# A change to a kernel

A Trainium2 kernel in raw Bass for eight cores. Each change is traced through the code before it is run; then its result is given, and at the end why.

## The inputs

From the reference program:

~~~python
D_MODEL = 1024
BATCH = 2
SEQ = 8192
DEPTH = 1
GRID_W = 64
HEAD_DIM = 64
A_Q_HEADS = 8
A_KV_HEADS = 2
A_GROUP = A_Q_HEADS // A_KV_HEADS
A_WIDTH = A_Q_HEADS * HEAD_DIM
B_HEADS = 4
B_V_DIM = 2 * HEAD_DIM
B_WIDTH = B_HEADS * B_V_DIM
ROPE_THETA = 10000.0
AXIAL_THETA = 10000.0
Q_BLOCK = 128
NORM_EPS = 1e-6
D_FF = -(-8 * D_MODEL // (3 * 256)) * 256
SPLIT_SIZES = (
    A_Q_HEADS * HEAD_DIM,
    A_KV_HEADS * HEAD_DIM,
    A_KV_HEADS * HEAD_DIM,
    B_HEADS * 2 * HEAD_DIM,
    B_HEADS * 2 * HEAD_DIM,
    B_HEADS * B_V_DIM,
    D_MODEL,
    D_MODEL,
)
IN_WIDTH = sum(SPLIT_SIZES)
def setup_inputs(seed: int = 0) -> dict:
    key = jax.random.key(seed)
    ks = jax.random.split(key, 20)
    def nrm(k, shape, scale):
        return jax.random.normal(k, shape, jnp.float32) * scale
    def gain(k, shape):
        return 1.0 + 0.02 * jax.random.normal(k, shape, jnp.float32)
    return {
        "x": nrm(ks[0], (BATCH, SEQ, D_MODEL), 1.0),
        "norm_mix": gain(ks[1], (DEPTH, D_MODEL)),
        "w_in": nrm(ks[2], (DEPTH, D_MODEL, IN_WIDTH), D_MODEL ** -0.5),
        "q_norm_a": gain(ks[3], (DEPTH, HEAD_DIM)),
        "k_norm_a": gain(ks[4], (DEPTH, HEAD_DIM)),
        "lambda_q1": nrm(ks[5], (DEPTH, HEAD_DIM), 0.1),
        "lambda_k1": nrm(ks[6], (DEPTH, HEAD_DIM), 0.1),
        "lambda_q2": nrm(ks[7], (DEPTH, HEAD_DIM), 0.1),
        "lambda_k2": nrm(ks[8], (DEPTH, HEAD_DIM), 0.1),
        "subln_b": gain(ks[9], (DEPTH, B_V_DIM)),
        "w_proj_a": nrm(ks[10], (DEPTH, A_WIDTH, D_MODEL), A_WIDTH ** -0.5),
        "w_proj_b": nrm(ks[11], (DEPTH, B_WIDTH, D_MODEL), B_WIDTH ** -0.5),
        "w_out": nrm(ks[12], (DEPTH, D_MODEL, D_MODEL), D_MODEL ** -0.5),
        "norm_ffn": gain(ks[13], (DEPTH, D_MODEL)),
        "w_gate_ffn": nrm(ks[14], (DEPTH, D_MODEL, D_FF), D_MODEL ** -0.5),
        "w_up_ffn": nrm(ks[15], (DEPTH, D_MODEL, D_FF), D_MODEL ** -0.5),
        "w_down_ffn": nrm(ks[16], (DEPTH, D_FF, D_MODEL), D_FF ** -0.5),
        "norm_final": gain(ks[17], (D_MODEL,)),
    }
~~~

## The kernel

This version passes the check below. Parts that the changes do not touch are left out, as marked.

~~~python
import math
from collections import namedtuple
from contextlib import ExitStack
import numpy as np
import concourse.bass as bass
import concourse.mybir as mybir
from concourse.bass_utils import run_bass_kernel_spmd
F32 = mybir.dt.float32
BF16 = mybir.dt.bfloat16
AF = mybir.ActivationFunctionType
ALU = mybir.AluOpType
AX = mybir.AxisListType
S = 8192
D = 1024
# ... lines 15 to 18 left out
NVEC = 3 * 1024 + 2 * 64 + 256
# ... lines 20 to 29 left out
def bc_mid(ap2d, h):
    (ps, pn), (s, n) = ap2d.ap
    return bass.AP(ap2d.tensor, ap2d.offset, [[ps, pn], [0, h], [s, n]])
def bc_last(ap2d, n):
    (ps, pn), (s, h) = ap2d.ap
    return bass.AP(ap2d.tensor, ap2d.offset, [[ps, pn], [s, h], [0, n]])
def bc_heads(ap3d, h):
    (ps, pn), (s0, n0), (s1, n1) = ap3d.ap
    return bass.AP(ap3d.tensor, ap3d.offset, [[ps, pn], [s0, n0], [0, h], [s1, n1]])
def heads(ap, h):
    return ap.rearrange("p (h d) -> p h d", h=h)
def wview(w, p=128):
    return w.ap().rearrange("(c p) n -> p c n", p=p)
# ... lines 43 to 45 left out
    def put(self, name, shape, dt):
        n = 4 if dt == F32 else 2
        for k in shape[1:]:
            n *= k
        t = self.nc.alloc_sbuf_tensor_at(name, shape, dt, offset=self.off)
        self.off += (n + 63) // 64 * 64
        assert self.off <= SBUF_END, (name, self.off)
        return t
    def many(self, k, name, shape, dt):
        return [self.put(f"{name}{i}", shape, dt) for i in range(k)]
def Sems(nc, es, prefix, names):
    return namedtuple("Sems", names)(*[es.enter_context(nc.semaphore(prefix + n)) for n in names.split()])
def build_program():
    nc = bass.Bass("TRN2", target_bir_lowering=False)
    def din(name, shape, dt=F32):
        return nc.dram_tensor(name, shape, dt, kind="ExternalInput")
    x_all = din("x_all", [S, D])
    tab_all = din("tab_all", [S, 256])
    w_kva = din("w_kva", [D, 256])
    w_kvb = din("w_kvb", [D, 1024])
    w_q = din("w_q", [D, 1024])
    w_g = din("w_g", [D, 2048])
    w_pa = din("w_pa", [512, D])
    w_pb = din("w_pb", [512, D])
    w_out = din("w_out", [D, D])
    w_gate = din("w_gate", [D, DFF])
# ... lines 72 to 77 stand in the diff
    kT_scr = nc.dram_tensor("kT_scr", [128, 5 * S], BF16, kind="Internal")
    vA_scr = nc.dram_tensor("vA_scr", [128, 64 * 130], BF16, kind="Internal")
    vB_scr = nc.dram_tensor("vB_scr", [128, 64 * 512], BF16, kind="Internal")
    xT_scr = nc.dram_tensor("xT_scr", [S, D], BF16, kind="Internal")
    g_scr = nc.dram_tensor("g_scr", [NOWN, 2048], BF16, kind="Internal")
    lA_scr = nc.dram_tensor("lA_scr", [16, 4 * 512], F32, kind="Internal")
    lB_scr = nc.dram_tensor("lB_scr", [16, 5 * 512], F32, kind="Internal")
    r_scr = nc.dram_tensor("r_scr", [32, 1024], F32, kind="Internal")
    ss_scr = nc.dram_tensor("ss_scr", [16, 512], F32, kind="Internal")
    rs_scr = nc.dram_tensor("rs_scr", [16, 512], F32, kind="Internal")
    wpa_scr = nc.dram_tensor("wpa_scr", [128, 4 * D], BF16, kind="Internal")
    wpb_scr = nc.dram_tensor("wpb_scr", [128, 4 * D], BF16, kind="Internal")
    wout_scr = nc.dram_tensor("wout_scr", [128, 8 * D], BF16, kind="Internal")
    wgate_scr = [nc.dram_tensor(f"wgate_scr{i}", [128, 8 * WIDTH[i]], BF16, kind="Internal") for i in range(6)]
    wup_scr = [nc.dram_tensor(f"wup_scr{i}", [128, 8 * WIDTH[i]], BF16, kind="Internal") for i in range(6)]
    wdown_scr = nc.dram_tensor("wdown_scr", [128, 22 * D], BF16, kind="Internal")
    x2_scr = nc.dram_tensor("x2_scr", [NOWN, D], F32, kind="Internal")
    with ExitStack() as es:
        es.enter_context(nc.allow_low_precision("bf16 matmul operands, fp32 accumulation"))
        PS = [es.enter_context(nc.psum_tensor(f"ps{i}", [128, 1024], F32)) for i in range(4)]
        m = SbufMap(nc, SBUF_FIRST)
        vec_b = m.put("vec_b", [128, NVEC], F32)
        ident_f = m.put("ident_f", [128, 128], F32)
        ident = m.put("ident_b", [128, 128], BF16)
        ones_f = m.put("ones_f", [128, 128], F32)
        ones_b = m.put("ones_b", [128, 128], BF16)
        eps_t = m.put("eps_t", [128, 1], F32)
# ... lines 105 to 114 stand in the diff
        gk_b = vec_b[:, 3136:3200]
        neglam_col = cst[:, 4:5]
        gcol = cst[:, 5:6]
        eps_col = eps_t[:, 0:1]
        qT_all = U1
        h2T = U1
        oaT = U2[:, 0:4 * NOWN].rearrange("p (h n) -> p h n", h=4)
        obT = U2[:, 4 * NOWN:8 * NOWN].rearrange("p (h n) -> p h n", h=4)
# ... lines 123 to 132 stand in the diff
        def const_dve(dve):
            dve.memset(ones_f[:], 1.0)
            dve.memset(ones_b[:], 1.0)
            dve.memset(eps_t[:], EPS)
            dve.wait_ge(c.idin, 16)
            dve.tensor_copy(ident[:], ident_f[:]).then_inc(c.ident, 1)
        def const_lam_dve(dve):
            dve.wait_ge(c.loaded, 32)
            dve.tensor_tensor(out=lam_w[:, 0:64], in0=vec_b[:, 3200:3264], in1=vec_b[:, 3264:3328], op=ALU.mult)
            dve.tensor_tensor(out=lam_w[:, 64:128], in0=vec_b[:, 3328:3392], in1=vec_b[:, 3392:3456], op=ALU.mult).then_inc(c.dve, 1)
            dve.wait_ge(c.dve, 1)
            dve.tensor_reduce(out=cst[:, 0:2], in_=lam_w[:].rearrange("p (a n) -> p a n", a=2), axis=AX.X, op=ALU.add).then_inc(c.dve, 1)
        def const_lam2_dve(dve):
            dve.wait_ge(c.act, 1)
            dve.tensor_tensor(out=cst[:, 4:5], in0=cst[:, 3:4], in1=cst[:, 2:3], op=ALU.subtract).then_inc(c.dve, 1)
            dve.wait_ge(c.dve, 3)
            dve.tensor_scalar(out=cst[:, 4:5], in0=cst[:, 4:5], scalar1=-LAMBDA_INIT, scalar2=None, op0=ALU.add)
            dve.tensor_scalar(out=cst[:, 5:6], in0=cst[:, 5:6], scalar1=1.0 - LAMBDA_INIT, scalar2=None, op0=ALU.mult).then_inc(c.dve, 1)
# ... lines 151 to 156 left out
        k_xt = m.many(4, "xt", [128, D], F32)
        k_junk = m.put("xjunk", [128, D], BF16)
        k_xg = m.many(3, "xg", [128, D], BF16)
        k_xT = m.many(4, "xT", [128, 8, 128], BF16)
# ... lines 161 to 166 left out
        k_zA = m.many(2, "zA", [128, 4, 128], F32)
        k_kg = m.put("kg", [128, 4, 128], F32)
        k_u1 = m.put("u1", [128, 512], F32)
        k_u2 = m.put("u2", [128, 512], F32)
        k_sqA = m.put("sqA", [128, 512], F32)
# ... lines 172 to 178 left out
        Wg = m.put("Wg", [128, 8, 2048], BF16)
        k_hs = m.put("hs", [128, 24], F32)
        q_hs = m.put("q_hs", [128, 24], F32)
        k_ss = m.put("xss", [128, 64], F32)
        k_ln = m.put("xln", [128, 4], F32)
        gx = m.put("gx", [128, 128], F32)
        xTo = [U2[:, i * 1024:(i + 1) * 1024].rearrange("p (c n) -> p c n", c=8) for i in range(4)]
        kstA = [U2[:, 6144 + i * 512:6656 + i * 512] for i in range(2)]
        k_postA = [U2[:, 7168 + i * 512:7680 + i * 512].rearrange("p (t c) -> p t c", t=4) for i in range(2)]
        WkvA = U2[:, 4096:6144].rearrange("p (c n) -> p c n", c=8)
        WkvB = U2[:, 8192:16384].rearrange("p (c n) -> p c n", c=8)
        Wq = U2[:, 16384:24576].rearrange("p (c n) -> p c n", c=8)
        q_Z = PS[0]
        pT_ap = PS[1][:, 0:512].bitcast(BF16)
        k_z = [PS[1][:, 512:768], PS[3][:, 512:768]]
        q_G = [PS[2][:, 0:512], PS[2][:, 512:1024]]
        pQT_ap = PS[3][:, 0:512].bitcast(BF16)
        pKT_ap = PS[3][:, 0:256].bitcast(BF16)
# ... lines 197 to 208 stand in the diff
        def xT_place(t):
            if t % 4 == 0:
                return xTo[t // 4 % 4], kxw[t // 4 % 4], t // 16
            n = t - t // 4 - 1
            return k_xT[n % 4], kxo[n % 4], n // 4
        def GATES(it):
            g, r = it // 4 - LAG, it % 4
# ... lines 216 to 237 stand in the diff
                        pool.wait_ge(c.loaded, 32)
                    pool.wait_ge(k.zA, 4 * (g + 1))
                    if g >= 1:
                        pool.wait_ge(k.u2, g)
                    pool.tensor_tensor(out=heads(k_kg[:].rearrange("p t c -> p (t c)"), 8), in0=heads(k_zA[g % 2][:].rearrange("p t c -> p (t c)"), 8),
                                       in1=bc_mid(gk_b, 8), op=ALU.mult).then_inc(k.kg, 1)
                if it >= 4 * LAG and it % 4 == 0:
                    qg_pool_tabx(pool, it // 4 - LAG)
            for g in range((NT + 4) // 4 - LAG + 1, NQ):
                qg_pool_tabx(pool, g)
        def qg_pool_tabx(pool, g):
            if g == 0:
                pool.wait_ge(k.gx, 1)
            pool.wait_ge(qt[g % 2], 16 * (g // 2 + 1))
            if g >= 2:
                pool.wait_ge(q.tA, g - 1)
            pool.tensor_tensor(out=q_tabx[g % 2][:], in0=q_tab[g % 2][:, 0:128], in1=gx[:], op=ALU.mult).then_inc(q.tabx, 1)
        def kv_load_tab(sp, g):
            if g >= 2:
                sp.wait_ge(k.u2, g - 1)
# ... lines 258 to 263 left out
        def kv_store_xT(sp, t):
            buf, sem, _ = xT_place(t)
            sp.wait_ge(k.xTe, t + 1)
            sp.dma_start(out=xT_scr.ap()[t * 128:(t + 1) * 128, :], in_=buf[:].rearrange("p c n -> p (c n)") if t % 4 else buf.rearrange("p c n -> p (c n)")).then_inc(sem, 16)
        def kv_store_vA(sp, g):
            sp.wait_ge(k.vA, 4 * (g + 1))
            sp.dma_start(out=vA_scr.ap()[:, g * 520:(g + 1) * 520], in_=vstA[g % 2][:].rearrange("p t c -> p (t c)")).then_inc(kvo[g % 2], 16)
        def kv_store_kT(sp, g):
            sp.wait_ge(k.kTe, g + 1)
# ... lines 273 to 276 left out
        def kv_sp(sp):
            for s_ in range(NIT + 5):
                t = s_
                if t < NT:
                    if t >= 4:
                        sp.wait_ge(k.xg, t - 3)
                        sp.wait_ge(k.ssq, t - 3)
                    sp.dma_start(out=k_xt[t % 4][:], in_=x_all.ap()[t * 128:(t + 1) * 128, :]).then_inc(kx[t % 4], 16)
# ... lines 285 to 309 left out
        def at_load0(sp, part):
            if part == 0:
                sp.wait_ge(k.xg, NT)
                sp.wait_ge(k.ssq, NT)
                sp.wait_ge(k.z, NT)
                sp.wait_ge(k.xT, NT)
# ... lines 316 to 319 left out
                sp.wait_ge(kko[0], 16 * (NG // 2 - 1))
                sp.wait_ge(kko[1], 16 * (NG // 2 - 1))
                sp.dma_start(out=kTs[0][:, 0:14 * 512], in_=kT_scr.ap()[:, 0:14 * 512]).then_inc(akv[0], 16)
                sp.dma_start(out=Vs[0][:], in_=vA_scr.ap()).then_inc(akv[0], 16)
            else:
                sp.wait_ge(kko[0], 16 * (NG // 2))
                sp.wait_ge(kko[1], 16 * (NG // 2))
                sp.dma_start(out=kTs[0][:, 14 * 512:S], in_=kT_scr.ap()[:, 14 * 512:S]).then_inc(a.klate, 16)
        def kv_pe_T(pe, t):
            pe.wait_ge(k.xg, t + 1)
            if t >= 1:
                pe.wait_ge(k.xTe, t)
            for cc in range(8):
                ins = pe.transpose(pT_ap[:, cc * 128:(cc + 1) * 128], k_xg[t % 3][:, cc * 128:(cc + 1) * 128], ident[:])
            ins.then_inc(k.xT, 1)
        def kv_pe_z(pe, t):
# ... lines 336 to 342 stand in the diff
                ins = pe.matmul(k_z[t % 2], lhsT=xT[:, cc, :], rhs=WkvA[:, cc, :], start=(cc == 0), stop=(cc == 7))
            ins.then_inc(k.z, 1)
        def kv_pe_kT(pe, g):
            pe.wait_ge(k.postA, g + 1)
            if g >= 2:
                pe.wait_ge(q.qTe, g - 1)
            elif g >= 1:
                pe.wait_ge(k.kTe, g)
            for jj in range(4):
                ins = pe.transpose(pKT_ap[:, jj * 128:(jj + 1) * 128], k_postA[g % 2][:, jj, :], ident[:])
            ins.then_inc(k.kT, 1)
# ... lines 354 to 360 stand in the diff
                pe.wait_ge(q.tB, g)
            for cc in range(8):
                pe.matmul(q_Z[:, 0:512], lhsT=xT[:, cc, :], rhs=Wq[:, cc, 0:512], start=(cc == 0), stop=(cc == 7))
                ins = pe.matmul(q_Z[:, 512:1024], lhsT=xT[:, cc, :], rhs=Wq[:, cc, 512:1024], start=(cc == 0), stop=(cc == 7))
            ins.then_inc(q.z, 1)
# ... lines 366 to 372 stand in the diff
                ins = pe.matmul(q_G[n % 2], lhsT=xT[:, cc, :], rhs=Wg[:, cc, (n % 4) * 512:(n % 4 + 1) * 512], start=(cc == 0), stop=(cc == 7))
            ins.then_inc(q.g, 1)
        def qg_pe_qT(pe, g):
            pe.wait_ge(q.postB, g + 1)
            pe.wait_ge(q.postA, g + 1)
            if g + 2 <= NG:
                pe.wait_ge(k.kTe, min(g + 2, NG))
            else:
                pe.wait_ge(q.qTe, g)
            for b in range(8):
                src = q_postA[g % 2] if b < 4 else q_postB[g % 2]
                ins = pe.transpose(pQT_ap[:, b * 128:(b + 1) * 128], src[:, (b % 4) * 128:(b % 4 + 1) * 128], ident[:])
            ins.then_inc(q.qT, 1)
        def kv_pe(pe):
            pe.wait_ge(c.ident, 1)
            kv_pe_T(pe, 0)
            for it in range(NIT):
                G, r = it // 4, it % 4
                g = G - LAG
                if it + 1 < NT:
                    kv_pe_T(pe, it + 1)
                if it < NT:
                    kv_pe_z(pe, it)
# ... lines 396 to 401 left out
                for n in GATES(it):
                    qg_pe_gate(pe, n)
        def kv_act_ssq(act, t):
            act.wait_ge(kx[t % 4], 16 * (t // 4 + 1))
            if t >= 1:
                act.wait_ge(k.ssq, t)
            act.activation(out=k_junk[:], in_=k_xt[t % 4][:], func=AF.Square, accum_out=k_ss[:, t:t + 1]).then_inc(k.ssq, 1)
        def kv_act_rs(act, g):
            four = slice(4 * g, 4 * g + 4)
            act.wait_ge(k.ssq, 4 * g + 4)
            if g >= 1:
                act.wait_ge(k.rsx, g)
            act.activation(out=k_ln[:], in_=k_ss[:, four], func=AF.Ln, scale=1.0 / D, bias=eps_col).then_inc(k.lnx, 1)
            act.wait_ge(k.lnx, g + 1)
            act.activation(out=k_rs[:, four], in_=k_ln[:], func=AF.Exp, scale=-0.5).then_inc(k.rsx, 1)
        def kv_act_hrs(act, g):
            act.wait_ge(k.hsum, g + 1)
            if g >= 1:
                act.wait_ge(k.hrs, g)
            act.activation(out=k_hs[:, 8:16], in_=k_hs[:, 0:8], func=AF.Ln, scale=1.0 / 64, bias=eps_col).then_inc(k.hln, 1)
            act.wait_ge(k.hln, g + 1)
            if g >= 1:
                act.wait_ge(k.postA, g)
            act.activation(out=k_hs[:, 16:24], in_=k_hs[:, 8:16], func=AF.Exp, scale=-0.5).then_inc(k.hrs, 1)
        def qg_act_hrs(act, g):
            act.wait_ge(q.hsum, g + 1)
            if g >= 1:
                act.wait_ge(q.hrs, g)
            act.activation(out=q_hs[:, 8:16], in_=q_hs[:, 0:8], func=AF.Ln, scale=1.0 / 64, bias=eps_col).then_inc(q.hln, 1)
            act.wait_ge(q.hln, g + 1)
            if g >= 1:
                act.wait_ge(q.postA, g)
            act.activation(out=q_hs[:, 16:24], in_=q_hs[:, 8:16], func=AF.Exp, scale=-0.5).then_inc(q.hrs, 1)
# ... lines 435 to 440 left out
        def kv_act(act):
            act.wait_ge(c.ident, 1)
            for t in range(4):
                kv_act_ssq(act, t)
            for it in range(NIT):
                G, r = it // 4, it % 4
# ... lines 447 to 456 left out
                if r == 1:
                    if 0 <= g < NQ:
                        act.wait_ge(q.z, g + 1)
                        if g >= 1:
                            act.wait_ge(q.hsum, g)
                        act.activation(out=q_sq[:], in_=q_Z[:, 0:512], func=AF.Square, scale=k_rs[:, 4 * g:4 * g + 1]).then_inc(q.sq, 1)
                    if 2 <= G < NG + 2:
                        n = G - 2
                        act.wait_ge(k.kT, n + 1)
                        if n >= 2:
                            act.wait_ge(kko[n % 2], 16 * (n // 2))
                        act.activation(out=kstA[n % 2], in_=pKT_ap, func=AF.Copy).then_inc(k.kTe, 1)
                    if 1 <= G < NG + 1:
                        n = G - 1
                        act.wait_ge(k.zA, 4 * (n + 1))
                        if n >= 1:
                            act.wait_ge(k.hsum, n)
                        act.activation(out=k_sqA[:], in_=k_zA[n % 2][:].rearrange("p t c -> p (t c)"), func=AF.Square).then_inc(k.sqA, 1)
# ... lines 475 to 480 stand in the diff
                if it + 4 < NT:
                    kv_act_ssq(act, it + 4)
        def kv_dve_xT(dve, t):
            buf, sem, before = xT_place(t)
            dve.wait_ge(k.xT, t + 1)
            if before:
                dve.wait_ge(sem, 16 * before)
                if t % 4:
                    told = [u for u in range(t) if u % 4 and u - u // 4 - 1 == t - t // 4 - 1 - 4][0]
                    dve.wait_ge(k.z, told + 1)
                else:
                    dve.wait_ge(q.g, 4 * (t // 4 - 4) + 4)
            dve.tensor_copy(buf[:].rearrange("p c n -> p (c n)") if t % 4 else buf.rearrange("p c n -> p (c n)"), pT_ap).then_inc(k.xTe, 1)
        def kv_dve_z(dve, t):
            g, j = t // 4, t % 4
            rs = k_rs[:, t:t + 1]
            zA = k_z[t % 2]
            dve.wait_ge(k.z, t + 1)
            if j == 0:
                dve.wait_ge(k.rsx, g + 1)
                if g >= 2:
                    dve.wait_ge(kvo[g % 2], 16 * (g // 2))
                    dve.wait_ge(k.kg, g - 1)
                    dve.wait_ge(k.sqA, g - 1)
            dve.tensor_scalar(out=k_zA[g % 2][:, j, :], in0=zA[:, 0:128], scalar1=rs, scalar2=None, op0=ALU.mult).then_inc(k.zA, 1)
            dve.tensor_scalar(out=heads(vstA[g % 2][:, j, :], 2)[:, :, 0:64], in0=heads(zA[:, 128:256], 2), scalar1=rs, scalar2=None,
                              op0=ALU.mult).then_inc(k.vA, 1)
        def kv_dve_norm(dve, g):
            tab = k_tab[g % 2]
            dve.wait_ge(k.sqA, g + 1)
            if g >= 1:
                dve.wait_ge(k.hln, g)
            dve.tensor_reduce(out=k_hs[:, 0:8], in_=heads(k_sqA[:], 8), axis=AX.X, op=ALU.add).then_inc(k.hsum, 1)
            dve.wait_ge(k.kg, g + 1)
            dve.wait_ge(kt[g % 2], 16 * (g // 2 + 1))
            if g >= 1:
                dve.wait_ge(k.postA, g)
            for half in range(2):
# ... lines 519 to 522 left out
                dve.tensor_tensor(out=u14, in0=kg4, in1=bc_heads(tab[:, two, 0:64], 2), op=ALU.mult)
                dve.tensor_tensor(out=u24[:, :, :, 0:32], in0=kg4[:, :, :, 32:64], in1=bc_heads(tab[:, two, 64:96], 2), op=ALU.mult)
                ins = dve.tensor_tensor(out=u24[:, :, :, 32:64], in0=kg4[:, :, :, 0:32], in1=bc_heads(tab[:, two, 96:128], 2), op=ALU.mult)
            ins.then_inc(k.u2, 1)
            dve.wait_ge(k.u2, g + 1)
            dve.tensor_tensor(out=k_u1[:], in0=k_u1[:], in1=k_u2[:], op=ALU.add).then_inc(k.usum, 1)
        def kv_dve_post(dve, g):
            dve.wait_ge(k.usum, g + 1)
            dve.wait_ge(k.hrs, g + 1)
            if g >= 2:
                dve.wait_ge(k.kT, g - 1)
            dve.tensor_tensor(out=heads(k_postA[g % 2].rearrange("p t c -> p (t c)"), 8), in0=heads(k_u1[:], 8),
                              in1=bc_last(k_hs[:, 16:24], 64), op=ALU.mult).then_inc(k.postA, 1)
        def qg_dve_rope(dve, z, tab, rs, sem):
            z3, t13, t23 = heads(z, 8), heads(k_t1[:], 8), heads(k_t2[:], 8)
            dve.scalar_tensor_tensor(out=t13, in0=z3, scalar=rs, in1=bc_mid(tab[:, 0:64], 8), op0=ALU.mult, op1=ALU.mult)
            dve.scalar_tensor_tensor(out=t23[:, :, 0:32], in0=z3[:, :, 32:64], scalar=rs, in1=bc_mid(tab[:, 64:96], 8), op0=ALU.mult, op1=ALU.mult)
            dve.scalar_tensor_tensor(out=t23[:, :, 32:64], in0=z3[:, :, 0:32], scalar=rs, in1=bc_mid(tab[:, 96:128], 8),
                                     op0=ALU.mult, op1=ALU.mult).then_inc(sem, 1)
        def qg_dve_B(dve, g):
            dve.wait_ge(q.sq, g + 1)
            if g >= 1:
                dve.wait_ge(q.hln, g)
            dve.tensor_reduce(out=q_hs[:, 0:8], in_=heads(q_sq[:], 8), axis=AX.X, op=ALU.add).then_inc(q.hsum, 1)
            dve.wait_ge(qt[g % 2], 16 * (g // 2 + 1))
            if g >= 1:
                dve.wait_ge(q.usum, g)
# ... lines 550 to 554 left out
        def qg_dve_A(dve, g):
# ... lines 556 to 559 left out
            if g >= 2:
                dve.wait_ge(q.postA, g - 1)
            dve.tensor_tensor(out=q_uq[g % 2][:], in0=k_t1[:], in1=k_t2[:], op=ALU.add).then_inc(q.usum, 1)
        def qg_dve_post(dve, g):
            dve.wait_ge(q.usum, g + 1)
            dve.wait_ge(q.hrs, g + 1)
            if g >= 2:
                dve.wait_ge(q.qT, g - 1)
            dve.tensor_tensor(out=heads(q_postA[g % 2][:], 8), in0=heads(q_uq[g % 2][:], 8), in1=bc_last(q_hs[:, 16:24], 64), op=ALU.mult).then_inc(q.postA, 1)
        def kv_dve(dve):
            dve.memset(vstA[0][:], 1.0)
            dve.memset(vstA[1][:], 1.0).then_inc(k.ones, 1)
            dve.wait_ge(k.ones, 1)
            kv_dve_xT(dve, 0)
            for it in range(NIT):
                G, r = it // 4, it % 4
                g = G - LAG
                if it + 1 < NT:
                    kv_dve_xT(dve, it + 1)
                if it == 5:
                    const_lam_dve(dve)
                    dve.tensor_copy(gx[:, 0:64], gq_b)
                    dve.tensor_copy(gx[:, 64:96], vec_b[:, 3104:3136])
                    dve.tensor_copy(gx[:, 96:128], vec_b[:, 3072:3104]).then_inc(k.gx, 1)
                if it == 12:
                    const_lam2_dve(dve)
                if 0 <= it - 1 < NT:
                    kv_dve_z(dve, it - 1)
# ... lines 588 to 597 left out
        def after_front(e):
            e.wait_ge(q.qTe, NQ)
            e.wait_ge(q.gst, 4 * NQ)
            e.wait_ge(k.kTe, NG)
            e.wait_ge(q.postA, NQ)
# ... lines 603 to 641 left out
        jx = [es.enter_context(nc.semaphore(f"j_xin{i}")) for i in range(3)]
        jvo = [es.enter_context(nc.semaphore(f"j_vout{i}")) for i in range(2)]
        jko = [es.enter_context(nc.semaphore(f"j_kout{i}")) for i in range(2)]
        jb = Sems(nc, es, "j_", "z vB zk post kT kTe")
        akv = [es.enter_context(nc.semaphore(f"a_kv{i}")) for i in range(2)]
        a = Sems(nc, es, "a_", "klate s p half pv lb acc oc oev lev lout l8 sum8 l2 r8 rsc rb oaT L0 l0c ddy dds dsq ss ssc sso c4 cln crs rso rsb obT")
# ... lines 648 to 674 left out
        def job_store_k(sp, gr):
            sp.wait_ge(jb.kTe, 4 * (gr + 1))
            sp.dma_start(out=kT_scr.ap()[:, S:5 * S].rearrange("p (b n) -> p b n", b=4)[:, :, gr * 512:(gr + 1) * 512], in_=j_k[gr % 2]).then_inc(jko[gr % 2], 16)
        def at_sp_sums(sp, ch):
            sp.wait_ge(a.lev, ch + 1)
            if ch < 16:
# ... lines 681 to 684 left out
                sp.dma_start(out=l8[:, 0:4, :], in_=bass.AP(lA_scr, ch * 2048, [[4, 128], [512, 4], [1, 4]])).then_inc(a.l8, 16)
            else:
# ... lines 687 to 692 left out
                sp.dma_start(out=l8[:], in_=bass.AP(lB_scr, n * 2560, [[4, 128], [512, 5], [1, 4]])).then_inc(a.l8, 16)
        def at_sp_recip(sp, ch):
            sp.wait_ge(a.r8, ch + 1)
            sp.dma_start(out=bass.AP(r_scr, ch * 1024, [[4, 128], [512, 2], [1, 4]]), in_=r8[:]).then_inc(a.rsc, 16)
# ... lines 697 to 701 left out
            sp.dma_start(out=r_f[:], in_=bass.AP(r_scr, ch * 1024, [[0, 128], [1, 1024]])).then_inc(a.rb, 16)
        def at_sp_ss(sp, n):
# ... lines 704 to 708 left out
            sp.dma_start(out=c4[:, 0, :], in_=bass.AP(ss_scr, n * 512, [[4, 128], [1, 4]])).then_inc(a.c4, 16)
        def at_sp_rs(sp, n):
            sp.wait_ge(a.crs, n + 1)
            sp.dma_start(out=bass.AP(rs_scr, n * 512, [[4, 128], [1, 4]]), in_=c4[:, 2, :]).then_inc(a.rso, 16)
# ... lines 713 to 715 left out
            sp.dma_start(out=rs_f[:], in_=bass.AP(rs_scr, n * 512, [[0, 128], [1, 512]])).then_inc(a.rsb, 16)
# ... lines 717 to 778 left out
            pe.matmul(L0_ap, lhsT=ones_f[:], rhs=accL[n % 2][:], start=True, stop=True).then_inc(a.L0, 1)
        def at_pe_ss(pe, n, ss_ap):
            pe.wait_ge(a.dsq, n + 1)
            pe.wait_ge(a.l0c, n + 1)
            pe.matmul(ss_ap, lhsT=ones_f[:], rhs=sq[:], start=True, stop=True).then_inc(a.ss, 1)
        def job_pe_kT(pe, jn):
            pe.wait_ge(jb.post, 2 * (jn + 1))
            pe.wait_ge(jb.vB, 2 * jn + 1)
            for b in range(4):
                ins = pe.transpose(j_H.bitcast(BF16)[:, b * 128:(b + 1) * 128], j_post[jn % 2][:, b * 128:(b + 1) * 128], ident[:])
            ins.then_inc(jb.kT, 1)
        def job_pe(pe, slot, second):
            jn, i = slot // 4, slot % 4
            if second:
                pass
            elif i == 0:
                pe.wait_ge(jx[jn % 3], 32 * (jn // 3 + 1))
# ... lines 796 to 802 stand in the diff
                pe.wait_ge(jb.kTe, jn + 1)
            c0 = 512 + 256 * i if i < 2 else 256 * (i - 2)
            for cc in range(4 * second, 4 * second + 4):
                ins = pe.matmul(j_H, lhsT=j_xT[jn % 3][:, cc, :], rhs=WkvB[:, cc, c0:c0 + 256], start=(cc == 0), stop=(cc == 7))
            if second:
                ins.then_inc(jb.z, 1)
        def at_pe_half(pe, g, e, start, stop):
            V3 = Vs[slot_of[g // 256]][:, 0:64 * 128].rearrange("p (t c) -> p t c", c=128)
            for mp, r0 in ((0, 64 * e), (1, 64 - 64 * e)):
                ins = pe.matmul(O_ap[:, 512 * mp:512 * mp + 512], lhsT=V3[r0:r0 + 64, g % 64, :], rhs=p_sb[g % NPB][r0:r0 + 64, 512 * mp:512 * mp + 512],
                                start=start, stop=stop)
            return ins
        def at_pe_first(pe, g):
            at_pe_half(pe, g, g % 2, g % 64 == 0, False).then_inc(a.half, 1)
        def at_pe_second(pe, g):
            pe.wait_ge(a.half, g - GB + 1)
            at_pe_half(pe, g, 1 - g % 2, False, g % 64 == 63).then_inc(a.pv, 1)
        def at_pe(pe):
            after_front(pe)
            nxt = 0
            for g in range(NSTEP):
# ... lines 824 to 860 left out
                elif t % 4 == 3:
# ... lines 862 to 898 left out
        def at_dve_oaT(dve, ch):
# ... lines 900 to 902 left out
            dve.tensor_tensor(out=oaT[0:64, u, cols], in0=o_f[0:64, 0:512], in1=r_f[0:64, 0:512], op=ALU.mult)
            dve.tensor_tensor(out=oaT[64:128, u, cols], in0=o_f[0:64, 512:1024], in1=r_f[0:64, 512:1024], op=ALU.mult).then_inc(a.oaT, 1)
# ... lines 905 to 909 left out
        def at_dve_rB(dve, n):
# ... lines 911 to 917 left out
            dve.tensor_scalar(out=r8[:, 1, :], in0=s8[:, 1, :], scalar1=neglam_col, scalar2=None, op0=ALU.mult).then_inc(a.r8, 1)
        def at_dve_dd(dve, n, part):
            if part == 0:
# ... lines 921 to 923 left out
                dve.tensor_tensor(out=dd[:, 0:512], in0=o_f[:, 0:512], in1=r_f[:, 0:512], op=ALU.mult)
            elif part == 1:
                dve.tensor_tensor(out=dd[:, 512:1024], in0=o_f[:, 512:1024], in1=r_f[:, 512:1024], op=ALU.mult).then_inc(a.ddy, 1)
            elif part == 2:
                dve.wait_ge(a.ddy, n + 1)
                dve.tensor_tensor(out=dd[:, 0:512], in0=dd[:, 0:512], in1=dd[:, 512:1024], op=ALU.add).then_inc(a.dds, 1)
            else:
                dve.wait_ge(a.dds, n + 1)
                dve.tensor_tensor(out=sq[:], in0=dd[:, 0:512], in1=dd[:, 0:512], op=ALU.mult).then_inc(a.dsq, 1)
# ... lines 933 to 937 left out
        def at_dve_ob(dve, n):
            h, qc = n // 4, n % 4
            dve.wait_ge(a.rsb, 16 * (n + 1))
            dve.scalar_tensor_tensor(out=obT[:, h, qc * 512:(qc + 1) * 512], in0=dd[:, 0:512], scalar=gcol, in1=rs_f[:],
                                     op0=ALU.mult, op1=ALU.mult).then_inc(a.obT, 1)
# ... lines 943 to 949 left out
        def job_dve_kT(dve, jn):
            gr, jj = jn // 4, jn % 4
            dve.wait_ge(jb.kT, jn + 1)
            if jj == 0 and gr >= 2:
                dve.wait_ge(jko[gr % 2], 16 * (gr // 2))
            dve.tensor_copy(j_k[gr % 2][:, :, jj * 128:(jj + 1) * 128], j_H.bitcast(BF16).rearrange("p (b n) -> p b n", b=4)).then_inc(jb.kTe, 1)
        def job_dve_v(dve, slot):
# ... lines 957 to 963 left out
            dve.tensor_scalar(out=j_v[gr % 2][:, jj, 256 * i:256 * i + 256], in0=j_H, scalar1=k_rs[:, jn:jn + 1], scalar2=None,
                              op0=ALU.mult).then_inc(jb.vB, 1)
        def job_dve_k(dve, slot):
# ... lines 967 to 974 left out
            dve.scalar_tensor_tensor(out=t13, in0=z3, scalar=rs, in1=bc_mid(tab[:, 0:64], 4), op0=ALU.mult, op1=ALU.mult)
            dve.scalar_tensor_tensor(out=t23[:, :, 0:32], in0=z3[:, :, 32:64], scalar=rs, in1=bc_mid(tab[:, 64:96], 4), op0=ALU.mult, op1=ALU.mult)
            dve.scalar_tensor_tensor(out=t23[:, :, 32:64], in0=z3[:, :, 0:32], scalar=rs, in1=bc_mid(tab[:, 96:128], 4),
                                     op0=ALU.mult, op1=ALU.mult).then_inc(jb.zk, 1)
            dve.wait_ge(jb.zk, n + 1)
            if i == 0 and jn >= 2:
                dve.wait_ge(jb.kT, jn - 1)
# ... lines 982 to 1039 left out
        w = Sems(nc, es, "w_", "in_")
        def cast_pool(pool):
            i = 0
            for src, scr, kc, parts in ((w_pa, wpa_scr, 4, 1), (w_pb, wpb_scr, 4, 1), (w_out, wout_scr, 8, 1), (w_down, wdown_scr, 22, 4)):
                for part in range(parts):
                    k0, k1 = part * kc // parts, (part + 1) * kc // parts
                    pool.wait_ge(a.pv, 64 * i + 36)
                    pool.dma_start(out=scr.ap().rearrange("p (c n) -> p c n", c=kc)[:, k0:k1, :], in_=wview(src)[:, k0:k1, :]).then_inc(w.in_, 16)
                    i += 1
            for sc in range(6):
                c0, c1 = sc * 512, sc * 512 + WIDTH[sc]
                for src, scr in ((w_gate, wgate_scr[sc]), (w_up, wup_scr[sc])):
                    pool.wait_ge(a.pv, 64 * i + 36)
                    pool.dma_start(out=scr.ap().rearrange("p (c n) -> p c n", c=8), in_=wview(src)[:, :, c0:c1]).then_inc(w.in_, 16)
# ... lines 1054 to 1073 left out
        mx = [es.enter_context(nc.semaphore(f"m_xin{i}")) for i in range(NP3)]
        mg = [es.enter_context(nc.semaphore(f"m_gin{i}")) for i in range(NP3)]
        mo = [es.enter_context(nc.semaphore(f"m_out{i}")) for i in range(2)]
        fg = [es.enter_context(nc.semaphore(f"f_wg{i}")) for i in range(2)]
        p = Sems(nc, es, "m_", "ya yb ta tb ysum yT ypT xo x2 ssq lnx rsx h2 h2tr h2T")
        f = Sems(nc, es, "f_", "gu e a y x3 o")
# ... lines 1080 to 1135 left out
        def mix_pe_xo(pe, t):
# ... lines 1137 to 1143 left out
            for cc in range(8):
                for hf in range(2):
                    ins = pe.matmul(XO[:, hf * 512:(hf + 1) * 512], lhsT=m_ypT[t % 2][:, cc, :], rhs=Wout[:, cc, hf * 512:(hf + 1) * 512],
                                    start=(cc == 0), stop=(cc == 7))
            ins.then_inc(p.xo, 1)
        def mix_pe_yT(pe, t):
# ... lines 1150 to 1154 left out
            for cc in range(8):
                ins = pe.transpose(pYT_ap[:, cc * 128:(cc + 1) * 128], m_yb[t % 2][:, cc * 128:(cc + 1) * 128], ident[:])
            ins.then_inc(p.yT, 1)
        def mix_pe_hT(pe, t):
# ... lines 1159 to 1163 left out
            for cc in range(8):
                ins = pe.transpose(pHT_ap[:, cc * 128:(cc + 1) * 128], m_h2[t % 2][:, cc * 128:(cc + 1) * 128], ident[:])
# ... lines 1166 to 1191 left out
        def mix_act_norm(act, t):
            st = m_st[t % 2]
            act.wait_ge(p.x2, t + 1)
            if t >= 1:
                act.wait_ge(p.ssq, t)
            if t >= 2:
                act.wait_ge(p.h2, t - 1)
            act.activation(out=m_junk[:], in_=m_x2[t % 2][:], func=AF.Square, accum_out=st[:, 0:1]).then_inc(p.ssq, 1)
            act.wait_ge(p.ssq, t + 1)
            act.activation(out=st[:, 1:2], in_=st[:, 0:1], func=AF.Ln, scale=1.0 / D, bias=eps_col).then_inc(p.lnx, 1)
            act.wait_ge(p.lnx, t + 1)
            act.activation(out=st[:, 2:3], in_=st[:, 1:2], func=AF.Exp, scale=-0.5).then_inc(p.rsx, 1)
# ... lines 1204 to 1220 left out
        def mix_dve_ta(dve, t):
# ... lines 1222 to 1225 left out
            dve.tensor_tensor(out=m_ta[:], in0=PS[0][:], in1=m_gt[t % NP3][:, 0:1024], op=ALU.mult).then_inc(p.ta, 1)
        def mix_dve_tb(dve, t):
            dve.wait_ge(p.yb, t + 1)
            dve.tensor_tensor(out=m_tb[:], in0=PS[1][:], in1=m_gt[t % NP3][:, 1024:2048], op=ALU.mult).then_inc(p.tb, 1)
# ... lines 1230 to 1240 left out
        def mix_dve_h2(dve, t):
            dve.wait_ge(p.rsx, t + 1)
            if t >= 2:
                dve.wait_ge(p.h2tr, t - 1)
            dve.scalar_tensor_tensor(out=m_h2[t % 2][:], in0=m_x2[t % 2][:], scalar=m_st[t % 2][:, 2:3], in1=gffn_b,
                                     op0=ALU.mult, op1=ALU.mult).then_inc(p.h2, 1)
# ... lines 1247 to 1279 left out
        fx = [es.enter_context(nc.semaphore(f"f_xin{i}")) for i in range(2)]
        fo = [es.enter_context(nc.semaphore(f"f_out{i}")) for i in range(2)]
# ... lines 1282 to 1311 left out
        def ff_pe_pair(pe, n):
# ... lines 1313 to 1325 left out
            for cc in range(8):
                pe.matmul(GU[:, 0:512], lhsT=Wgs[i][:, cc, cols], rhs=h2T[:, cc, tk], start=(cc == 0), stop=(cc == 7))
            for cc in range(8):
                ins = pe.matmul(GU[:, 512:1024], lhsT=Wus[i][:, cc, cols], rhs=h2T[:, cc, tk], start=(cc == 0), stop=(cc == 7))
# ... lines 1330 to 1362 left out
        def ff_act_norm(act, t):
            act.wait_ge(f.x3, t + 1)
            if t >= 1:
                act.wait_ge(f.o, t)
                act.wait_ge(p.ssq, NQ + t)
            act.activation(out=f_junk[:], in_=f_x3[:], func=AF.Square, accum_out=f_st[:, 0:1]).then_inc(p.ssq, 1)
            act.wait_ge(p.ssq, NQ + t + 1)
            act.activation(out=f_st[:, 1:2], in_=f_st[:, 0:1], func=AF.Ln, scale=1.0 / D, bias=eps_col).then_inc(p.lnx, 1)
            act.wait_ge(p.lnx, NQ + t + 1)
            act.activation(out=f_st[:, 2:3], in_=f_st[:, 1:2], func=AF.Exp, scale=-0.5).then_inc(p.rsx, 1)
# ... lines 1373 to 1381 left out
        def ff_dve(dve):
            for grp in range(2):
                for j in range(44):
# ... lines 1385 to 1388 left out
                    dve.tensor_tensor(out=aT[:, kk, hf * 512:(hf + 1) * 512], in0=f_e[n % 2][:], in1=PS[n % 2][:, 512:1024], op=ALU.mult).then_inc(f.a, 1)
                for tt in range(8):
# ... lines 1391 to 1397 left out
                    dve.wait_ge(p.rsx, NQ + t + 1)
                    if t >= 2:
                        dve.wait_ge(fo[i], 16 * (t // 2))
                    dve.scalar_tensor_tensor(out=f_o[i][:], in0=f_x3[:], scalar=f_st[:, 2:3], in1=gfin_b, op0=ALU.mult, op1=ALU.mult).then_inc(f.o, 1)
        sp, pool, pe, act, dve = nc.sync, nc.gpsimd, nc.tensor, nc.scalar, nc.vector
# ... lines 1403 to 1425 left out
def _rope_tab(ang):
    c, s = np.cos(ang), np.sin(ang)
    return np.concatenate([c, c], axis=1), np.concatenate([-s, s], axis=1)
def _host_inputs(inputs):
    f = lambda a: np.ascontiguousarray(np.asarray(a, dtype=np.float32))
    x = f(inputs["x"])
    w_in = f(inputs["w_in"])[0]
    w_kva = w_in[:, 512:768]
    w_kvb = np.concatenate([w_in[:, 1792:2304], w_in[:, 1280:1792]], axis=1)
    order = [0, 4, 1, 5, 2, 6, 3, 7]
    aq = np.concatenate([w_in[:, h * 64:(h + 1) * 64] for h in order], axis=1)
    w_q = np.concatenate([aq, w_in[:, 768:1280]], axis=1)
    w_g = w_in[:, 2304:4352]
    vecs = np.concatenate([f(inputs["norm_mix"])[0], f(inputs["norm_ffn"])[0], f(inputs["norm_final"]),
                           f(inputs["q_norm_a"])[0], f(inputs["k_norm_a"])[0],
                           f(inputs["lambda_q1"])[0], f(inputs["lambda_k1"])[0], f(inputs["lambda_q2"])[0], f(inputs["lambda_k2"])[0]])[None, :]
    pos = np.arange(S, dtype=np.float32)
    inv16 = (10000.0 ** (-np.arange(0, 32, 2, dtype=np.float32) / 32)).astype(np.float32)
    inv32 = (10000.0 ** (-np.arange(0, 64, 2, dtype=np.float32) / 64)).astype(np.float32)
    row = np.floor(pos / 64).astype(np.float32)
    col = (pos - row * 64).astype(np.float32)
    angA = np.concatenate([row[:, None] * inv16[None, :], col[:, None] * inv16[None, :]], axis=1).astype(np.float32)
    ang1 = (pos[:, None] * inv32[None, :]).astype(np.float32)
    tcA, tsA = _rope_tab(angA)
    tc1, ts1 = _rope_tab(ang1)
    tab = np.ascontiguousarray(np.concatenate([tcA, tsA, tc1, ts1], axis=1).astype(np.float32))
    common = {
# ... lines 1453 to 1458 stand in the diff
    in_maps = []
    for c in range(8):
        b, qb = c // 4, c % 4
        m = dict(common)
        own = np.arange(qb * NOWN, (qb + 1) * NOWN).reshape(NQ, 1, 128)
        other = np.concatenate([np.arange(0, qb * NOWN), np.arange((qb + 1) * NOWN, S)]).reshape(NQ, 3, 128)
        rows = np.concatenate([own, other], axis=1).reshape(S)
        m["x_all"] = x[b][rows]
        m["tab_all"] = tab[rows]
        in_maps.append(m)
    return in_maps
def kernel(**inputs):
    in_maps = _host_inputs(inputs)
    if "nc" not in _NC_CACHE:
        _NC_CACHE["nc"] = build_program()
    nc = _NC_CACHE["nc"]
    res = run_bass_kernel_spmd(nc, in_maps, core_ids=list(range(8)))
    outp = np.empty((2, S, D), dtype=np.float32)
# ... lines 1477 to 1480 left out
~~~

## The check

Each version is built for the chip and then run in the instruction-level simulator with its race detector on. The run must end, and the outputs must be finite and agree with the reference within bounds. A version can fail by a data race, a semaphore race, a deadlock, NaN or inf, wrong values, a read of memory that it has not written, or a refusal by the build. The simulator fills memory that was never written with NaN and refuses most reads of bytes that still belong to an earlier tile. The race detector takes semaphore waits and drains, with what follows from them, as order. Queue order serves between TensorE's matmuls and transposes, except in the row-tile case below; on another engine it does not order a compute instruction's write after an earlier compute instruction's read, whatever the distance. It also counts as data races, when nothing orders them, two engines on one PSUM bank and 32-partition quadrant, reads included; two matmuls from different row tiles of one tiling mode into one bank and quadrant; and two Pool instructions in which different Q7 cores both read or both write the same 16 partitions, the cores being counted from each operand's start partition. A wait on an engine's compute instruction covers its earlier compute instructions. Most reads of SBUF or PSUM bytes last written under another tensor's name are refused, padding included.

## Change 1, to the kernel above

~~~diff
--- before.py
+++ after.py
@@ -72,6 +72,7 @@
     w_up = din("w_up", [D, DFF])
     w_down = din("w_down", [DFF, D])
     vecs = din("vecs", [1, NVEC])
+    gmix_col = din("gmix_col", [128, 8])
     subln_col = din("subln_col", [128, 1])
     ident_in = din("ident", [128, 128])
     out = nc.dram_tensor("out", [NOWN, D], F32, kind="ExternalOutput")
@@ -105,10 +106,10 @@
         cst = m.put("cst", [128, 16], F32)
         lam_w = m.put("lam_w", [128, 128], F32)
         k_rs = m.put("xrs", [128, 64], F32)
+        gcol8 = m.put("gcol8", [128, 8], F32)
         U1 = m.put("U1", [128, 8, NOWN], BF16)
         U2 = m.put("U2", [128, 12 * NOWN], BF16)
         stage_off = m.off
-        gmix_b = vec_b[:, 0:1024]
         gffn_b = vec_b[:, 1024:2048]
         gfin_b = vec_b[:, 2048:3072]
         gq_b = vec_b[:, 3072:3136]
@@ -123,10 +124,10 @@
         aT = U2[:, 0:22 * 1024].rearrange("p (k n) -> p k n", k=22)
         pYT_ap = PS[2][:, 0:512].bitcast(BF16)
         pHT_ap = PS[2][:, 512:1024].bitcast(BF16)
-        c = Sems(nc, es, "c_", "idin gmix loaded ident dve act")
+        c = Sems(nc, es, "c_", "idin gcol loaded ident dve act")
         def const_sp(sp):
             sp.dma_start(out=ident_f[:], in_=ident_in.ap()).then_inc(c.idin, 16)
-            sp.dma_start(out=vec_b[:, 0:1024], in_=bass.AP(vecs, 0, [[0, 128], [1, 1024]])).then_inc(c.gmix, 16)
+            sp.dma_start(out=gcol8[:], in_=gmix_col.ap()).then_inc(c.gcol, 16)
         def const_rest_sp(sp):
             sp.dma_start(out=vec_b[:, 1024:NVEC], in_=bass.AP(vecs, 1024, [[0, 128], [1, NVEC - 1024]])).then_inc(c.loaded, 16)
             sp.dma_start(out=cst[:, 5:6], in_=subln_col.ap()).then_inc(c.loaded, 16)
@@ -197,12 +198,13 @@
         kx = [es.enter_context(nc.semaphore(f"k_xin{i}")) for i in range(4)]
         kt = [es.enter_context(nc.semaphore(f"k_tab{i}")) for i in range(2)]
         qt = [es.enter_context(nc.semaphore(f"q_tab{i}")) for i in range(2)]
+        kws = [es.enter_context(nc.semaphore(f"k_win{i}")) for i in range(4)]
         kxo = [es.enter_context(nc.semaphore(f"k_xTout{i}")) for i in range(4)]
         kxw = [es.enter_context(nc.semaphore(f"k_xTown{i}")) for i in range(4)]
         kko = [es.enter_context(nc.semaphore(f"k_kout{i}")) for i in range(2)]
         kvo = [es.enter_context(nc.semaphore(f"k_vout{i}")) for i in range(2)]
         qout = [es.enter_context(nc.semaphore(f"q_gout{i}")) for i in range(4)]
-        k = Sems(nc, es, "k_", "wa wq wg wb ones ssq lnx rsx xg xT xTe z zA vA kg sqA hsum hln hrs u2 usum postA kT kTe gx")
+        k = Sems(nc, es, "k_", "ws ones ssq lnx rsx xg xT xTe z zA vA kg sqA hsum hln hrs u2 usum postA kT kTe gx")
         q = Sems(nc, es, "q_", "z g gst sq hsum hln hrs tabx tB postB tA usum postA qT qTe")
         def own_it(g):
             return 4 * (g + LAG)
@@ -216,22 +218,55 @@
             if not 0 <= g < NQ:
                 return []
             return [4 * g + b for b in ([], [0], [1, 2], [3])[r]]
+        def w_stage(n):
+            if n < 13:
+                return U1[:, 2 * (n % 4):2 * (n % 4) + 2, :].rearrange("p b n -> p (b n)").bitcast(F32)
+            return U1[:, 2 * (n % 4):2 * (n % 4) + 2, 1024:2048].bitcast(F32)
+        def w_load(pool, n):
+            if n >= 4:
+                pool.wait_ge(k.ws, n - 3)
+            if n == 0:
+                pool.dma_start(out=w_stage(0).rearrange("p (c n) -> p c n", c=8), in_=wview(w_kva)).then_inc(kws[0], 16)
+            elif n < 5:
+                pool.dma_start(out=w_stage(n).rearrange("p (c n) -> p c n", c=2), in_=wview(w_q)[:, 2 * n - 2:2 * n, :]).then_inc(kws[n % 4], 16)
+            elif n < 13:
+                pool.dma_start(out=w_stage(n), in_=wview(w_g)[:, n - 5, :]).then_inc(kws[n % 4], 16)
+            else:
+                pool.dma_start(out=w_stage(n), in_=wview(w_kvb)[:, n - 13, :].rearrange("p (b n) -> p b n", b=2)).then_inc(kws[n % 4], 16)
+        def w_scale(pool, n):
+            pool.wait_ge(kws[n % 4], 16 * (n // 4 + 1))
+            if n == 0:
+                pool.wait_ge(c.gcol, 16)
+                for cc in range(8):
+                    ins = pool.tensor_scalar(out=WkvA[:, cc, :], in0=w_stage(0)[:, cc * 256:(cc + 1) * 256], scalar1=gcol8[:, cc:cc + 1], scalar2=None, op0=ALU.mult)
+            elif n < 5:
+                for cc in range(2 * n - 2, 2 * n):
+                    ins = pool.tensor_scalar(out=Wq[:, cc, :], in0=w_stage(n)[:, (cc % 2) * 1024:(cc % 2 + 1) * 1024], scalar1=gcol8[:, cc:cc + 1], scalar2=None, op0=ALU.mult)
+            elif n < 13:
+                ins = pool.tensor_scalar(out=Wg[:, n - 5, :], in0=w_stage(n), scalar1=gcol8[:, n - 5:n - 4], scalar2=None, op0=ALU.mult)
+            else:
+                ins = pool.tensor_scalar(out=WkvB[:, n - 13, :].rearrange("p (b n) -> p b n", b=2), in0=w_stage(n), scalar1=gcol8[:, n - 13:n - 12], scalar2=None, op0=ALU.mult)
+            ins.then_inc(k.ws, 1)
+        def WEIGHTS(it):
+            return {2: [0], 3: [1, 2], 4: [3, 4], 5: [5, 6], 6: [7, 8], 7: [9, 10], 8: [11, 12]}.get(it, [])
         def kv_pool(pool):
-            pool.dma_start(out=WkvA, in_=wview(w_kva)).then_inc(k.wa, 16)
-            pool.wait_ge(c.gmix, 16)
+            for n in range(4):
+                w_load(pool, n)
             for it in range(NT + 6):
                 t = it
                 if t < NT:
                     pool.wait_ge(kx[t % 4], 16 * (t // 4 + 1))
                     if t >= 3:
                         pool.wait_ge(k.xT, t - 2)
-                    pool.tensor_tensor(out=k_xg[t % 3][:], in0=k_xt[t % 4][:], in1=gmix_b, op=ALU.mult).then_inc(k.xg, 1)
-                if it < 4:
-                    pool.dma_start(out=Wq[:, 2 * it:2 * it + 2, :], in_=wview(w_q)[:, 2 * it:2 * it + 2, :]).then_inc(k.wq, 16)
-                if 3 <= it < 7:
-                    pool.dma_start(out=Wg[:, :, (it - 3) * 512:(it - 2) * 512], in_=wview(w_g)[:, :, (it - 3) * 512:(it - 2) * 512]).then_inc(k.wg, 16)
-                if 32 <= it < 48 and it % 2 == 0:
-                    pool.dma_start(out=WkvB[:, it // 2 - 16, :], in_=wview(w_kvb)[:, it // 2 - 16, :]).then_inc(k.wb, 16)
+                    pool.tensor_copy(k_xg[t % 3][:], k_xt[t % 4][:]).then_inc(k.xg, 1)
+                for n in WEIGHTS(it):
+                    w_scale(pool, n)
+                    if n + 4 < 13:
+                        w_load(pool, n + 4)
+                if 16 <= it < 24:
+                    w_scale(pool, it - 3)
+                if 12 <= it < 20:
+                    w_load(pool, it + 1)
                 if 6 <= it < NT + 4 and it % 4 == 2:
                     g = it // 4 - 1
                     if g == 0:
@@ -336,7 +371,7 @@
             xT, _, _ = xT_place(t)
             pe.wait_ge(k.xTe, t + 1)
             if t == 0:
-                pe.wait_ge(k.wa, 16)
+                pe.wait_ge(k.ws, 1)
             if t >= 2:
                 pe.wait_ge(k.vA, t - 1)
             for cc in range(8):
@@ -354,7 +389,7 @@
         def qg_pe_q(pe, g):
             xT, _, _ = xT_place(4 * g)
             if g == 0:
-                pe.wait_ge(k.wq, 64)
+                pe.wait_ge(k.ws, 5)
             else:
                 pe.wait_ge(q.sq, g)
                 pe.wait_ge(q.tA, g)
@@ -366,7 +401,7 @@
         def qg_pe_gate(pe, n):
             xT, _, _ = xT_place(4 * (n // 4))
             if n == 0:
-                pe.wait_ge(k.wg, 64)
+                pe.wait_ge(k.ws, 13)
             if n >= 2:
                 pe.wait_ge(q.gst, n - 1)
             for cc in range(8):
@@ -475,6 +510,10 @@
                 if r == 3:
                     if 0 <= g - 1 < NQ:
                         act.wait_ge(q.qT, g)
+                        if g - 1 == 0:
+                            act.wait_ge(k.ws, 13)
+                        if g - 1 == 8:
+                            act.wait_ge(k.ws, 21)
                         act.activation(out=qT_all[:, :, (g - 1) * 128:g * 128], in_=pQT_ap.rearrange("p (b n) -> p b n", b=8), func=AF.Copy).then_inc(q.qTe, 1)
                 for n in GATES(it):
                     qg_act_gate(act, n)
@@ -796,7 +835,7 @@
                 if jn >= 1:
                     pe.wait_ge(jb.vB, 2 * jn)
                 else:
-                    pe.wait_ge(k.wb, 128)
+                    pe.wait_ge(k.ws, 21)
             elif i <= 2:
                 pe.wait_ge(jb.zk, 2 * jn + i)
             else:
@@ -1453,6 +1492,7 @@
         "w_kva": np.ascontiguousarray(w_kva), "w_kvb": np.ascontiguousarray(w_kvb), "w_q": np.ascontiguousarray(w_q), "w_g": np.ascontiguousarray(w_g),
         "w_pa": np.concatenate([f(inputs["w_proj_a"])[0][h * 64:(h + 1) * 64] for h in order], axis=0), "w_pb": f(inputs["w_proj_b"])[0], "w_out": f(inputs["w_out"])[0],
         "w_gate": f(inputs["w_gate_ffn"])[0], "w_up": f(inputs["w_up_ffn"])[0], "w_down": f(inputs["w_down_ffn"])[0],
+        "gmix_col": np.ascontiguousarray(f(inputs["norm_mix"])[0].reshape(8, 128).T),
         "vecs": np.ascontiguousarray(vecs), "subln_col": np.ascontiguousarray(f(inputs["subln_b"])[0][:, None]),
         "ident": np.eye(128, dtype=np.float32),
     }
~~~

### Trace

1. Hunks in order.
 - `gmix_col` becomes a DRAM input [128, 8].
 - `gcol8` is a new F32 [128, 8] tile before U1; `gmix_b` goes.
 - Semaphore c.gmix becomes c.gcol; `const_sp` loads gcol8 and no longer vec_b[:, 0:1024].
 - kws[0..3] arrive; k.wa, k.wq, k.wg, k.wb become k.ws.
 - `w_stage`, `w_load`, `w_scale` and `WEIGHTS` are added; Pool stages F32 weights in U1, scales them and writes WkvA, Wq, Wg and WkvB. The x cast becomes `tensor_copy`.
 - PE waits become k.ws 1, 5, 13 and, in `job_pe`, 21.
 - ACT waits for k.ws 13 and 21 before writes of qT_all.
 - The host builds gmix_col.

2. Algebra and layout. The host gives `reshape(8, 128).T`, so element [p, c] is norm_mix[128c + p]. `wview` uses "(c p) n -> p c n", so weight row 128c + p lies at [p, c], and `gcol8[:, cc:cc + 1]` scales chunk cc. The x transposes also go by chunks of 128 features. Formerly (x·g)W was scaled by rs later; now it is x(gW), with the same rs afterwards. xT_scr now holds unscaled x. Its printed consumer is the job matmul with WkvB, which is scaled for n = 13..20. Q, gates, K and V read Wq, Wg and WkvA, all scaled. Values agree up to bf16 rounding.

3. Stage shapes. S = 8192 and 16 own groups of 128 rows give NOWN = 2048. U1 is [128, 8, 2048] bf16, 32 KiB per partition.
 - For n < 13 a slot is two rows, 4096 bf16 or 2048 F32. n = 0 needs 8×256 = 2048; n = 1..4 need 2×1024; n = 5..12 need 2048. All fill it exactly.
 - For n ≥ 13 a slot is 2 rows × 1024 bf16, or [2, 512] F32; the source chunk of 1024 is split to [2, 512] and the output WkvB[:, n-13, :] likewise.
 - Index ends: n = 4 gives Wq chunks 6 and 7, n = 12 gives Wg chunk 7, n = 20 gives WkvB chunk 7. For n in 1..4 the first cc is even, so `(cc % 2) * 1024` starts at 0.

4. Operand legality. Every Pool operand lies in SBUF, starts at partition 0, and takes an F32 [128, 1] scalar. Each Q7 core therefore stays on its own 16 partitions in successive instructions. The DMAs are now F32 to F32, and a plain copy on the GpSimd queue is allowed. Later scales follow on the same queue.

5. Slot reuse, first trips. Loads 0..3 are issued before the loop. At it = 2, scale 0 waits kws[0] ≥ 16; load 4 then waits k.ws ≥ 1. At it = 3, scale 1, load 5 (k.ws ≥ 2), scale 2, load 6 (≥ 3). Does a load overwrite a stage still being read? `pool.wait_ge(k.ws, n - 3)` requires scale n-4 complete, and that is the slot's former reader. The increment rides on the last of the eight instructions for n = 0, and a wait on it covers the earlier ones. At it = 8, scale 12 makes k.ws 13.

6. Slot reuse, later trips. Load 13 at it = 12 waits k.ws ≥ 10, so scale 9 (slot 1) is done; its rows 2:4 lie in the same slot. Loads 14..16 come at it = 13..15. At it = 16, scale 13 waits kws[1] ≥ 64 (loads 1, 5, 9, 13), then load 17 waits k.ws ≥ 14. At it = 19, scale 16, then load 20. At it = 23, scale 20 makes k.ws 21.

7. Could kws counts be met by mixed increments? The Trainium skill warns of two DMAs in flight on one semaphore. Load n+4 is issued after k.ws ≥ n+1, which follows the scale that waited for load n's full count. One DMA per kws semaphore is in flight, so the warned case does not arise. Only Pool raises k.ws, and the thresholds are monotone.

8. U1 against qT_all. ACT writes columns (g-1)·128 to g·128 of all eight rows. For g-1 = 0 it waits k.ws 13, so all full-width stages have been read. Loads 13..20 then use only columns 1024:2048, while g-1 = 0..7 touch columns 0..1023: no byte is shared. At g-1 = 8 the first column is 1024, and `act.wait_ge(k.ws, 21)` follows the last stage read. Later groups are behind that wait on ACT. Everything is addressed under the name U1.

9. PE readers. `kv_pe_z` at t = 0 waits k.ws 1, covering WkvA; `qg_pe_q` at g = 0 waits 5, covering Wq (n = 1..4); the first gate waits 13, covering Wg; job 0 waits 21. Readers after the first are behind these on PE. WkvB (U2 8192:16384) is now filled from it = 16 rather than 32; the printed U2 views xTo, WkvA, kstA, k_postA and Wq end at 8192 or start at 16384. Left-out lines could hold other views of U2 and are not guessed at.

10. Deadlock. Pool up to scale 0 needs only the x, gcol8 and first weight loads, so scale 0 completes without PE; PE z(0) then runs. Pool at it = 3 needs k.xT 1, which is T(0), issued before z(0). At it = 6, k.zA 4 needs z(3), which needs only WkvA. Pool at it = 8 needs k.xT 6, from T(5) in PE trip 4. Even for LAG = 1, whose line is unseen, T(5) precedes the trip-4 query matmul, and that waits only for k.ws 5, reached at Pool it = 4 before the tabx there. The first gate falls in trip 4·LAG + 1, after T(6), so k.ws 13 comes without it. That early tabx needs k.gx at DVE it = 5, whose xT(6) precedes the gate too. ACT's waits stand in the r == 3 trips of g = 1 and g = 9. Pool up to it = 23 needs k.xT 21, and k.kg's `k.zA` and `k.u2` belong to earlier groups. For g-1 = 8 the ACT trip is at least 39, well behind. No cycle appears.

11. The x cast. `tensor_copy` still waits kx and, for t ≥ 3, k.xT t-2, so k_xg's slot of three is free. The removed `c.gmix` wait went with gmix_b. vec_b[:, 0:1024] is never written now, and its named reader is gone; printed vec_b reads start at 1024 or later. The table work still waits c.loaded.

12. Resources. gcol8 adds 64 bytes; the SBUF total cannot be formed from the printed lines. Semaphores rise by one (four removed, five added).

13. Weighing. No fault has been found. The riskiest new access is the late staging DMA into U1 columns 1024:2048 beside ACT's writes of qT_all, closed by the disjoint columns and `act.wait_ge(k.ws, 21)`. Remaining doubt lies in the `.bitcast(F32)` of a strided 3-D slice, the unseen SBUF margin and left-out users of U1 or U2. The forecast is a pass.

Verdict before the run: it passes the check (chance of passing: 87 in 100).

### Result

The version passed the check. It also gave the right result on a Trainium2 chip.

## Why change 1 passed

A near version deadlocked:

~~~text
DeadlockException: Deadlock detected!
simulate(): machine quiescent with 5 timeline(s) still parked — deadlock:
  Core 0: PL waits for an instruction of its own.
  Core 0: PL is stuck at I-1958 (EventSemaphore, just before kernel.py:235): k_ws (Sem134) is 13 and must be >= 14. PL I-1961 (TensorScalarPtr, kernel.py:248) would add 1, but comes 3 instructions after this wait, on the same engine; 7 more instructions would add to it.
  Core 0: DVE is stuck at I-44231 (EventSemaphore, just before kernel.py:532): k_xT (Sem140) is 17 and must be >= 18. PE I-2753 (Matmult, kernel.py:368) would add 1, but comes 9 instructions after I-2744, where PE is stuck; 46 more instructions would add to it.
[cut]
~~~

From that version to this one:

~~~diff
--- before.py
+++ after.py
@@ -264,8 +264,8 @@
                     if n + 4 < 13:
                         w_load(pool, n + 4)
+                if 16 <= it < 24:
+                    w_scale(pool, it - 3)
                 if 12 <= it < 20:
                     w_load(pool, it + 1)
-                if 16 <= it < 24:
-                    w_scale(pool, it - 3)
                 if 6 <= it < NT + 4 and it % 4 == 2:
                     g = it // 4 - 1
~~~

The easiest place to break is Pool's own order at trips 16 to 19, where a scale and a load share a trip.

`pool.wait_ge(k.ws, n - 3)` makes load n wait for scale n-4. At it = 16, `w_load(pool, it + 1)` is load 17 and needs k.ws 14. The fourteenth increment is scale 13's, issued by `w_scale(pool, it - 3)` in the same trip. Here the scale comes first, so the wait can be met; trips 17 to 19 repeat this with 15, 16 and 17.

The near version loads first. Its message matches: k_ws "is 13 and must be >= 14", and I-1961 "comes 3 instructions after this wait, on the same engine". Wait, DMA, kws wait and scale make that distance. The "7 more instructions" are scales 14 to 20. Pool waits on itself; DVE's stop at k_xT 17 likely follows, since Pool cannot cast row tile 17 for PE. The deciding rule comes from code and message: a wait whose missing count can come only from later instructions on its own queue never ends.

The slot reuse and PE thresholds hold through the same k.ws counts, and U1 through them and the split at column 1024.

The trace in hindsight. The forecast was right. Step 6 decided it: it runs it = 16 as scale 13, then load 17 waiting for 14, which is the order the near version reverses. Step 10 checked the cross-engine waits and found no cycle, but did not name this order as the risk, and step 13 ranked the staging writes beside qT_all higher.

Step 10 is false where it clears LAG = 1. Pool's tabx at it = 4 would then wait for k.gx, which DVE raises only after xT(6); that needs T(6) and so Pool's own cast of row tile 6 at it = 6, behind the wait. That would be a deadlock with or without the change, so the passing runs mean that LAG is not 1. Step 9's list also omits obT and aT, printed views of U2 that overlap WkvB; `at_dve_ob` and `ff_dve` write them in later phases, so the earlier fill does not meet them.

Step 10 worked round the unseen LAG line; steps 9 and 12 rested on left-out views and space, and said so. The pass settles the `.bitcast(F32)` of the sliced stage, the SBUF margin and the left-out U1 or U2 users for this checker. The separate chip run gave the right result.

To carry over. When one engine both refills a ring of stage slots and frees them, take each trip where both happen and check that the freeing instruction is issued before the refill whose wait needs its count.
